# A change to a kernel

A Trainium2 kernel in Tile for eight cores. Each change is traced through the code before it is run; then its result is given, and at the end why.

## The inputs

From the reference program:

~~~python
D_MODEL = 1024
BATCH = 1
SEQ = 2048
DEPTH = 1
PLE_DIM = 256
D_RG = D_MODEL // 2
RG_BLOCKS = 8
RG_BLOCK = D_RG // RG_BLOCKS
CONV_WIDTH = 4
RG_C = 8.0
D_HG = D_MODEL // 2
HG_HEAD_DIM = 128
HG_HEADS = D_HG // HG_HEAD_DIM
HG_CHUNK = 64
D_MIX = D_RG + D_HG
D_IN = 2 * D_RG + 4 * D_HG
EPS = 1e-6
kernel_name = "hymba_style_rglru_hgrn2_block"
_drawn_inputs = setup_float32
def setup_float32(seed: int = 0) -> dict:
    key = jax.random.key(0)
    ks = jax.random.split(key, 20)
    f32 = jnp.float32
    nrm = lambda k, shape, scale: scale * jax.random.normal(k, shape, f32)
    u = jax.random.uniform(ks[10], (DEPTH, D_RG), f32, minval=0.9, maxval=0.999)
    s = u ** (1.0 / RG_C)
    rg_lambda = jnp.log(s) - jnp.log1p(-s)
    return {
        "x": jax.random.normal(ks[0], (BATCH, SEQ, D_MODEL), f32),
        "p": jax.random.normal(ks[1], (DEPTH, BATCH, SEQ, PLE_DIM), f32),
        "norm_mix_w": 1.0 + nrm(ks[2], (DEPTH, D_MODEL), 0.1),
        "w_in": nrm(ks[3], (DEPTH, D_MODEL, D_IN), D_MODEL ** -0.5),
        "conv_w": nrm(ks[4], (DEPTH, CONV_WIDTH, D_RG), CONV_WIDTH ** -0.5),
        "conv_b": nrm(ks[5], (DEPTH, D_RG), 0.01),
        "rg_wa": nrm(ks[6], (DEPTH, RG_BLOCKS, RG_BLOCK, RG_BLOCK), RG_BLOCK ** -0.5),
        "rg_ba": nrm(ks[7], (DEPTH, D_RG), 0.1),
        "rg_wx": nrm(ks[8], (DEPTH, RG_BLOCKS, RG_BLOCK, RG_BLOCK), RG_BLOCK ** -0.5),
        "rg_bx": nrm(ks[9], (DEPTH, D_RG), 0.1),
        "rg_lambda": rg_lambda,
        "hg_lb": nrm(ks[11], (DEPTH + 1, D_HG), 0.1),
        "hg_norm_w": 1.0 + nrm(ks[12], (DEPTH, HG_HEAD_DIM), 0.1),
        "w_out": nrm(ks[13], (DEPTH, D_MIX, D_MODEL), D_MIX ** -0.5),
        "ple_norm_w": 1.0 + nrm(ks[14], (DEPTH, D_MODEL), 0.1),
        "w_ple_gate": nrm(ks[15], (DEPTH, D_MODEL, D_MODEL), D_MODEL ** -0.5),
        "b_ple_gate": nrm(ks[16], (DEPTH, D_MODEL), 0.1),
        "w_ple_proj": nrm(ks[17], (DEPTH, PLE_DIM, D_MODEL), PLE_DIM ** -0.5),
        "final_norm_w": 1.0 + nrm(ks[18], (D_MODEL,), 0.1),
    }
def setup_float32(seed=0):
    import zlib
    import numpy as np
    out = dict(_drawn_inputs(seed))
    spreads = {}
    factors = {'conv_b': 2.691,
     'rg_ba': 8.0,
     'rg_bx': 7.498,
     'hg_lb': 8.0,
     'ple_norm_w': 3.428,
     'b_ple_gate': 3.397}
    for name, (base, spread) in spreads.items():
        noise = np.random.default_rng([zlib.crc32(name.encode()), seed]).standard_normal(out[name].shape)
        drawn = base * np.exp(spread * noise) if base else spread * noise
        out[name] = __import__('jax').numpy.asarray(drawn.astype(out[name].dtype))
    for name, factor in factors.items():
        out[name] = (out[name] * factor).astype(out[name].dtype)
    return out
def setup_inputs():
    return {k: jnp.asarray(v).astype(jnp.bfloat16) for k, v in setup_float32(0).items()}
~~~

## The kernel

This version passes the check below. Parts that the changes do not touch are left out, as marked.

~~~python
import math
import numpy as np
from concourse import bass, mybir
from concourse.libnrt import PhysicalAddress, get_fabric, logical_to_physical_core_id
AF = mybir.ActivationFunctionType
ALU = mybir.AluOpType
AX = mybir.AxisListType
BF = mybir.dt.bfloat16
F32 = mybir.dt.float32
def input_shard_spec():
    return {"p": (None, None, ("core_a", "core_b", "hbm"), None)}
NCOL = 80
# ... lines 13 to 22 left out
def kernel(tc, ins, outs):
    nc = tc.nc
    out = outs[0]
    with tc.sbuf_pool(name="sb", bufs=1) as sb, tc.sbuf_pool(name="wp", bufs=6) as wp, tc.psum_pool(
        name="ps", bufs=1
    ) as ps, tc.manual_schedule(
        engines={mybir.EngineType.PE, mybir.EngineType.Activation, mybir.EngineType.DVE, mybir.EngineType.Pool}
    ):
        _body(tc, nc, ins, out, sb, wp, ps)
def _body(tc, nc, ins, out, sb, wp, ps):
    V, S, G, T = nc.vector, nc.scalar, nc.gpsimd, nc.tensor
    ET = mybir.EngineType
    SHARE = {"tf": "A", "aa": "A", "h2_0": "A", "logf": "B", "uu": "B", "h2_1": "B", "bcs": "C", "y2": "C", "h1_0": "C", "dd": "D", "h1_1": "D", "tr": "xn", "h2w0": "xn", "dg": "F", "h2w1": "F", "m0": "kk", "hn0": "xc", "hn1": "ti", "hT0": "kmT", "hT1": "mlt", "ot0": "q", "hs": "xab", "hl": "D0"}
    def st(shape, dt, name):
        return sb.tile(shape, dt, name=name, tag=SHARE.get(name, name))
    def pj():
        return ps.tile([128, 512], F32, name="pj", tag="pj", bufs=4)
    def sm():
        return ps.tile([128, 512], F32, name="sm", tag="sm", bufs=2)
    def tp():
        return ps.tile([128, 1024], BF, name="tp", tag="tp", bufs=2)
    xs = st([128, 2, 1024], BF, "xs")
    xh = st([3, 1024], BF, "xh")
    psb = st([128, 2, 256], BF, "psb")
    wpj = st([128, 2, 1024], BF, "wpj")
    prow = st([57, 128], BF, "prow")
    tab = st([128, NCOL], F32, "tab")
    fwb = st([128, 1024], BF, "fwb")
    brow = st([1, 1024], BF, "brow")
    ctab = nc.inline_tensor(_core_table(), name="core_table")
    x = ins["x"][0]
    warm = st([128, 1], F32, "warm")
    V.memset(warm[:], 0.0)
    S.activation(out=warm[:], in_=warm[:], func=AF.Exp)
    pid = nc.sync.partition_id()
    for n in range(2):
        nc.sync.dma_start(out=xs[:, n, :], in_=x[bass.ds(pid * 256 + n * 128, 128), :])
    nc.sync.dma_start(out=xh[:], in_=x[bass.ds((pid * 256 + 2045) % 2048, 3), :])
    def rows(eng, lo, n, src):
        eng.dma_start(out=prow[lo : lo + n, :], in_=src)
    ident = st([128, 128], BF, "ident")
    mhalf = st([128, 4], F32, "mhalf")
    wbd = [st([128, 4, 128], BF, nm + "_bd") for nm in ("rg_wa", "rg_wx")]
    rows(S, 0, 8, ins["norm_mix_w"][0].rearrange("(k p) -> k p", p=128))
    rows(S, 8, 16, ins["conv_w"][0].rearrange("j (k p) -> (j k) p", p=128))
    rows(S, 24, 4, ins["conv_b"][0].rearrange("(k p) -> k p", p=128))
    rows(S, 36, 4, ins["rg_lambda"][0].rearrange("(k p) -> k p", p=128))
    rows(G, 40, 8, ins["hg_lb"][:, :].rearrange("a (k p) -> (a k) p", p=128))
    rows(G, 28, 4, ins["rg_ba"][0].rearrange("(k p) -> k p", p=128))
    rows(G, 32, 4, ins["rg_bx"][0].rearrange("(k p) -> k p", p=128))
    rows(G, 48, 1, ins["hg_norm_w"][:, :])
    rows(G, 49, 8, ins["ple_norm_w"][0].rearrange("(k p) -> k p", p=128))
    G.memset(ident[:], 1.0)
    G.affine_select(out=ident[:], in_=ident[:], compare_op=ALU.is_equal, fill=0.0, base=0, pattern=[[-1, 128]], channel_multiplier=1)
    dmy = st([128, 512], BF, "dmy")
    V.memset(dmy[:], 0.0)
    def keep_warm(cnt):
        for _ in range(cnt):
            a = pj()
            T.matmul(a[:], lhsT=dmy[:, 0:128], rhs=dmy[:], start=True, stop=True)
    V.memset(mhalf[:], -0.5)
    V.memset(wbd[0][:], 0.0)
    V.memset(wbd[1][:], 0.0)
    def wchunk(src, eng, gate=False):
        t = wp.tile([128, 8, 512], BF, name="wc", tag="wc")
        if gate:
            V.memset(t[:, 0, 0:1], 0.0)
        eng.dma_start(out=t[:], in_=src.rearrange("(k p) c -> p k c", p=128))
        return t
    w_in = ins["w_in"][0]
    W = {}
    def wload(key, idx):
        W[key] = wchunk(w_in[:, idx * 512 : (idx + 1) * 512], nc.sync)
    wload("f", 3)
    nc.sync.dma_start(out=psb[:], in_=ins["p"][0, 0].rearrange("(b p) d -> p b d", p=128))
    nc.sync.dma_start(out=tab[:], in_=ctab[bass.ds(pid, 1), :].to_broadcast([128, NCOL]))
    wload("xa", 0)
    for nm, t in zip(("rg_wa", "rg_wx"), wbd):
        src = ins[nm][0].rearrange("(b two) i j -> two i b j", two=2)
        for h in range(2):
            nc.sync.dma_start(out=t[h * 64 : h * 64 + 64, :, h * 64 : h * 64 + 64], in_=src[h])
    wload("v", 4)
    wload("q", 2)
    wload("g", 5)
    wload("ga", 1)
    nc.sync.dma_start(out=brow[:], in_=ins["b_ple_gate"][:, :])
    nc.sync.dma_start(out=wpj[:], in_=ins["w_ple_proj"][0].rearrange("(k p) c -> p k c", p=128))
    wo = [wchunk(ins["w_out"][0][:, 0:512], nc.sync)]
    ones_bf = st([128, 128], BF, "ones_bf")
    V.memset(ones_bf[:], 1.0)
    ones_f = st([128, 256], F32, "ones_f")
    V.memset(ones_f[:], 1.0)
    eps_t = st([128, 1], F32, "eps_t")
    V.memset(eps_t[:], 1e-6)
    lnsc = st([128, 1], F32, "lnsc")
    V.memset(lnsc[:], math.log(128.0**-0.5))
    lnhalf = st([128, 1], F32, "lnhalf")
    V.memset(lnhalf[:], math.log(0.5))
    tiny = st([128, 1], F32, "tiny")
    V.memset(tiny[:], 1e-36)
    cmask = st([128, 128], BF, "cmask")
    xT = st([128, 8, 260], BF, "xT")
    xn = st([128, 2, 1024], BF, "xn")
    xhn = st([3, 1024], BF, "xhn")
    junk = st([128, 1024], BF, "junk")
    junk2 = st([128, 1024], BF, "junk2")
    ss = st([128, 4], F32, "ss")
    rs = st([128, 4], F32, "rs")
# ... lines 131 to 140 stand in the diff
    G.affine_select(out=cmask[:], in_=cmask[:], compare_op=ALU.is_ge, fill=0.0, base=0, pattern=[[1, 128]], channel_multiplier=-1)
    PT = st([128, 2, 512], BF, "PT")
    G.memset(PT[:], 0.0)
    pc = st([128, 57], F32, "pc")
    nwb = st([128, 16], BF, "nwb")
    keep_warm(12)
    for n in range(2):
        V.tensor_scalar(xn[:, n, :], xs[:, n, :], rs[:, n : n + 1], None, ALU.mult)
        if n == 0:
            pcp = tp()
            T.transpose(pcp[:, 0:57], prow[:], ident[:57, :57])
            V.tensor_copy(pc[:], pcp[:, 0:57])
            V.tensor_copy(nwb[:, 0:8], pcp[:, 0:8])
# ... lines 154 to 160 stand in the diff
            T.transpose(d[:, kk_ * 128 : kk_ * 128 + 128], src[:, k * 128 : k * 128 + 128], ident[:])
        V.tensor_tensor(dst[:, 0:NV, :], ta[:, 0 : NV * 128].rearrange("p (k t) -> p k t", k=NV), nwb[:, wcol : wcol + NV].unsqueeze(2).to_broadcast([128, NV, 128]), ALU.mult)
        for k in range(NV, 8):
            S.activation(out=dst[:, k, :], in_=tb[:, (k - NV) * 128 : (k - NV) * 128 + 128], func=AF.Copy, scale=pc[:, pcb + k : pcb + k + 1])
    for n in range(2):
        trans_T(xT[:, :, 4 + n * 128 : 132 + n * 128], xn[:, n, :], 0)
        keep_warm(2)
# ... lines 168 to 178 stand in the diff
            for k in range(2):
                T.matmul(a[:], lhsT=pT[:, k, n * 128 : n * 128 + 128], rhs=wpj[:, k, hf * 512 : hf * 512 + 512], start=k == 0, stop=k == 1)
            S.activation(out=pp[:, n, hf * 512 : hf * 512 + 512], in_=a[:], func=AF.Copy, scale=0.5)
    lam = pc[:, 36:40]
    sp1 = st([128, 4], F32, "sp1")
    sp2 = st([128, 4], F32, "sp2")
    sp8n = st([128, 4], F32, "sp8n")
    sp1b = st([128, 4], F32, "sp1b")
    lbm = st([128, 4], F32, "lbm")
    lbe = st([128, 8], F32, "lbe")
    lA = st([128, 4], F32, "lA")
    lAn = st([128, 4], F32, "lAn")
    lB = st([128, 4], F32, "lB")
    hba = st([128, 8], F32, "hba")
    V.tensor_scalar(sp1[:], lam, -1.0, None, ALU.mult)
    V.tensor_tensor(sp2[:], sp1[:], lam, ALU.min)
    V.tensor_scalar(sp1[:], sp1[:], 0.0, None, ALU.max)
    V.tensor_tensor(lbm[:], pc[:, 40:44], pc[:, 44:48], ALU.max)
    V.tensor_tensor(lbe[:, 0:4], pc[:, 40:44], lbm[:], ALU.subtract)
    V.tensor_tensor(lbe[:, 4:8], pc[:, 44:48], lbm[:], ALU.subtract)
    V.tensor_scalar(hba[:], pc[:, 28:36], 0.5, None, ALU.mult)
    S.activation(out=lbe[:], in_=lbe[:], func=AF.Exp)
    S.activation(out=sp2[:], in_=sp2[:], func=AF.Exp)
    def params():
        V.tensor_tensor(lbm[:], lbe[:, 0:4], lbe[:, 4:8], ALU.add)
        V.reciprocal(lbm[:], lbm[:])
        V.tensor_tensor(lB[:], lbe[:, 4:8], lbm[:], ALU.mult)
        V.tensor_scalar(lA[:], lB[:], 0.5, None, ALU.mult)
        V.tensor_scalar(lAn[:], lB[:], -0.5, None, ALU.mult)
        V.tensor_tensor(lB[:], lbe[:, 0:4], lbm[:], ALU.mult)
        V.tensor_tensor(lB[:], lB[:], lA[:], ALU.add)
        V.tensor_copy(nwb[:, 8:16], pc[:, 49:57])
    def proj(key, pair):
        a = pj()
        for i in range(2):
            cb = pair * 2 + i
            for k in range(8):
                T.matmul(a[:, i * 256 : i * 256 + 256], lhsT=W[key][:, k, cb * 128 : cb * 128 + 128], rhs=xT[:, k, 4:260], start=k == 0, stop=k == 7)
# ... lines 217 to 232 stand in the diff
    ti = st([128, 4, 256], BF, "ti")
    trs = st([128, 4], F32, "trs")
    tf = st([128, 4, 256], F32, "tf")
# ... lines 236 to 264 stand in the diff
            cb = 2 * pr + i
            T.matmul(a[:, i * 256 : i * 256 + 256], lhsT=wbd[gi][:, cb, :], rhs=xc[:, cb, :], start=True, stop=True)
        for i in range(2):
            cb = 2 * pr + i
            if gi == 0:
# ... lines 270 to 327 stand in the diff
    ya = st([128, 4, 256], BF, "ya")
    m0 = st([128, 4, 128], F32, "m0")
    m01 = st([128, 4, 128], BF, "m01")
    m01a = st([128, 4, 128], F32, "m01a")
    ex1 = st([128, 8, 33], F32, "ex1")
    rx1 = st([128, 8, 33], F32, "rx1")
    ex1b = ex1[:].bitcast(BF)
    rx1b = rx1[:].bitcast(BF)
    ex2 = st([128, 8, 64], BF, "ex2")
    rx2 = st([128, 8, 64], BF, "rx2")
    exL = st([128, 4], F32, "exL")
    rxL = st([128, 8, 4], F32, "rxL")
    exH = st([128, 4], F32, "exH")
# ... lines 341 to 370 stand in the diff
        V.tensor_tensor(tmp[:], rxL[:].rearrange("p i b -> p b i").unsqueeze(2).to_broadcast([128, 4, 8, 8]), mm.unsqueeze(1).to_broadcast([128, 4, 8, 8]), ALU.mult)
        V.tensor_reduce(wr[:], tmp[:], AX.X, ALU.add)
# ... lines 373 to 390 stand in the diff
        gs = st([128, 4, 256], BF, "gs")
# ... lines 392 to 416 stand in the diff
                T.matmul(a[:, h * 128 + 64 : h * 128 + 128], lhsT=km[:, 2 * h + n, :], rhs=qm[:, 2 * h + n, 64:128], start=True, stop=True)
                T.matmul(a[0:64, h * 128 : h * 128 + 64], lhsT=km[:, 2 * h + n, 0:64], rhs=qm[:, 2 * h + n, 0:64], start=True, stop=True)
            av = a[:].rearrange("p (h c) -> p h c", h=4)
# ... lines 420 to 435 stand in the diff
                S.activation(out=junk[:, 0:128], in_=o[:, h * 128 : h * 128 + 128], func=AF.Square, scale=128.0**-0.5, accum_out=v[:, h : h + 1])
# ... lines 437 to 450 stand in the diff
            ons.append(on)
        def yb_block(n):
            t0 = tp()
            for h in range(4):
                T.transpose(t0[:, h * 128 : h * 128 + 128], ons[n][:, h * 128 : h * 128 + 128], ident[:])
            V.scalar_tensor_tensor(yb[:, n], t0[:, 0:512].rearrange("p (h c) -> p h c", h=4), pc[:, 48:49], gs[:, :, n * 128 : n * 128 + 128], ALU.mult, ALU.mult)
        acc = {}
        def wout(n, hf, part):
            if part == 0:
                acc[n, hf] = pj()
            a = acc[n, hf]
            for k in range(4):
# ... lines 463 to 479 stand in the diff
        def h1_adds(n):
            h1, sst = h1s[n], ssts[n]
            for hf in range(2):
                V.tensor_tensor(h1[:, hf * 512 : hf * 512 + 512], acc[n, hf][:], xs[:, n, hf * 512 : hf * 512 + 512], ALU.add)
                S.activation(out=junk[:, 0:512], in_=h1[:, hf * 512 : hf * 512 + 512], func=AF.Square, scale=1.0 / 32.0, accum_out=sst[:, hf : hf + 1])
        def h1_norm(n):
            h1, sst, rst = h1s[n], ssts[n], rsts[n]
            G.tensor_scalar(rst[:, 0:1], sst[:, 0:1], sst[:, 1:2], 1e-6, ALU.add, ALU.add)
            G.tensor_tensor(rst[:, 0:1], rst[:, 0:1], mhalf[:, 0:1], ALU.pow)
            hn = st([128, 1024], BF, f"hn{n}")
            V.tensor_scalar(hn[:], h1[:], rst[:, 0:1], None, ALU.mult)
            return hn
        def h1_block(n):
            h1_adds(n)
            return h1_norm(n)
        def tr_block(n, hn):
            hT = st([128, 8, 128], BF, f"hT{n}")
            trans_T(hT, hn, 8)
            return hT
        def gate_mm(n, hf, hT, quarters=1, lo=0, hi=None):
            res = []
            w = 512 // quarters
            for qd in range(lo, quarters if hi is None else hi):
                a = pj()
                T.matmul(a[:, 0:w], lhsT=ones_bf[0:1, :], rhs=brow[:, hf * 512 + qd * w : hf * 512 + qd * w + w], start=True, stop=False)
                for k in range(8):
                    T.matmul(a[:, 0:w], lhsT=hT[:, k, :], rhs=wg[hf][:, k, qd * w : qd * w + w], start=False, stop=k == 7)
                res.append(a)
            return res
        def h1p(n):
            G.tensor_tensor(h1s[n][:], h1s[n][:], pp[:, n, :], ALU.add)
        def fin(n, hf, res):
            h1, h2, sst = h1s[n], h2s[n], ssts[n]
            w = 512 // len(res)
            for qd, a in enumerate(res):
                cs = slice(hf * 512 + qd * w, hf * 512 + qd * w + w)
                tg = sb.tile([128, 512], BF, name="tg", tag="tg", bufs=2)
                S.activation(out=tg[:, 0:w], in_=a[:, 0:w], func=AF.Tanh, scale=0.5)
                g2 = sb.tile([128, 512], BF, name="g2", tag="g2", bufs=2)
                V.tensor_tensor(g2[:, 0:w], tg[:, 0:w], pp[:, n, cs], ALU.mult)
                V.tensor_tensor(h2[:, cs], g2[:, 0:w], h1[:, cs], ALU.add)
                S.activation(out=junk[:, 0:w], in_=h2[:, cs], func=AF.Square, scale=1.0 / 32.0, accum_out=sst[:, 2 + hf + qd : 3 + hf + qd])
        def outp(n):
            h2, sst, rst = h2s[n], ssts[n], rsts[n]
            G.tensor_scalar(rst[:, 1:2], sst[:, 2:3], sst[:, 3:4], 1e-6, ALU.add, ALU.add)
# ... lines 525 to 544 stand in the diff
                r = arm.logical % 8
                p0 = PhysicalAddress.from_phys(logical_to_physical_core_id(arm.logical - r, 0))
                if r:
                    mask = fab.get_dma_mask(pa.rid, int(pa.se_id), p0.rid, int(p0.se_id))
                    for pc_ in range(pieces):
                        ps_ = slice(pc_ * w, pc_ * w + w)
                        sem = cc.sems[sb0 + pc_ * 2 + (0 if r < 4 else 1)]
                        cc.remote_dma(full[ps_, r - 1, n, :], ot[ps_, :], remote_sem=sem, pid=p0.pnc, routing_id=p0.rid, dma_engine_mask=mask)
                else:
                    cc.wait_entry_barrier(synchronizes=[full[:, :, n, :]])
                    nc.sync.dma_start(out=oblk[:, 0, :], in_=ot[:])
                    for pc_ in range(pieces):
                        ps_ = slice(pc_ * w, pc_ * w + w)
                        cc.wait_inc(cc.sems[sb0 + pc_ * 2], 3 * 16, acquire=[full[ps_, 0:3, n, :]])
# ... lines 559 to 586 stand in the diff
        a11 = gate_mm(1, 1, hT1, 2)
        fin(1, 0, a10)
        fin(1, 1, a11)
        ot1 = outp(1)
        send(1, ot1)
~~~

## The check

Each version is built for the chip and then run in the instruction-level simulator with its race detector on. The run must end, and the outputs must be finite and agree with the reference within bounds. A version can fail by a data race, a semaphore race, a deadlock, NaN or inf, wrong values, a read of memory that it has not written, or a refusal by the build. The simulator fills memory that was never written with NaN and refuses most reads of bytes that still belong to an earlier tile. Tile gives a tile its slot at its first write; tiles of one tag take their slots in the order in which the code first writes them, while other ready work may be reordered; a deadlock over slots is found when the kernel is built. The race detector takes semaphore waits and drains, with what follows from them, as order. Queue order serves between TensorE's matmuls and transposes, except in the row-tile case below; on another engine it does not order a compute instruction's write after an earlier compute instruction's read, whatever the distance. It also counts as data races, when nothing orders them, two engines on one PSUM bank and 32-partition quadrant, reads included; two matmuls from different row tiles of one tiling mode into one bank and quadrant; and two Pool instructions in which different Q7 cores both read or both write the same 16 partitions, the cores being counted from each operand's start partition. A wait on an engine's compute instruction covers its earlier compute instructions. Most reads of SBUF or PSUM bytes last written under another tensor's name are refused, padding included.

## Change 1, to the kernel above

~~~diff
--- before.py
+++ after.py
@@ -131,10 +131,12 @@
     def rstd(dst, src, np_):
         G.tensor_scalar(dst, src, 1.0 / 1024.0, 1e-6, ALU.mult, ALU.add)
         G.tensor_tensor(dst, dst, mhalf[:np_, 0:1], ALU.pow)
-    S.activation(out=junk[:], in_=xs[:, 0, :], func=AF.Square, accum_out=ss[:, 0:1])
-    rstd(rs[:, 0:1], ss[:, 0:1], 128)
-    V.tensor_tensor_reduce(out=junk2[:], in0=xs[:, 1, :], in1=xs[:, 1, :], op0=ALU.mult, op1=ALU.add, scale=1.0, scalar=0.0, accum_out=ss[:, 1:2])
-    rstd(rs[:, 1:2], ss[:, 1:2], 128)
+    ss2 = st([128, 4], F32, "ss2")
+    for n in range(2):
+        S.activation(out=junk[:, 0:512], in_=xs[:, n, 0:512], func=AF.Square, scale=1.0 / 32.0, accum_out=ss[:, n : n + 1])
+        V.tensor_tensor_reduce(out=junk2[:, 0:512], in0=xs[:, n, 512:1024], in1=xs[:, n, 512:1024], op0=ALU.mult, op1=ALU.add, scale=1.0 / 1024.0, scalar=0.0, accum_out=ss2[:, n : n + 1])
+        G.tensor_scalar(rs[:, n : n + 1], ss[:, n : n + 1], ss2[:, n : n + 1], 1e-6, ALU.add, ALU.add)
+        G.tensor_tensor(rs[:, n : n + 1], rs[:, n : n + 1], mhalf[:, 0:1], ALU.pow)
     S.activation(out=junk[:3, :], in_=xh[:], func=AF.Square, accum_out=ss[:3, 2:3])
     rstd(rs[:3, 2:3], ss[:3, 2:3], 3)
     G.memset(cmask[:], 1.0)
@@ -154,7 +156,8 @@
     NV = 5
     def trans_T(dst, src, wcol):
         pcb = 0 if wcol == 0 else 49
-        ta, tb = tp(), tp()
+        ta = tp()
+        tb = ps.tile([128, 1024], BF, name="tb", tag="sm", bufs=2)
         for k in range(8):
             d = ta if k < NV else tb
             kk_ = k if k < NV else k - NV
@@ -168,11 +171,6 @@
     V.tensor_scalar(xhn[:], xh[:], rs[:3, 2:3], None, ALU.mult)
     pT = st([128, 2, 256], BF, "pT")
     pp = st([128, 2, 1024], BF, "pp")
-    t0 = tp()
-    for k in range(2):
-        for n in range(2):
-            T.transpose(t0[:, k * 256 + n * 128 : k * 256 + n * 128 + 128], psb[:, n, k * 128 : k * 128 + 128], ident[:])
-    ppt = t0
     def ppmm(n):
         for hf in range(2):
             a = pj()
@@ -217,16 +215,19 @@
         return a
     def c2(a):
         return a[:].rearrange("p (c t) -> p c t", c=2)
-    t0 = tp()
-    t0v = t0[:, 0:32].rearrange("p (k t) -> p k t", k=8)
-    for k in range(8):
-        T.transpose(t0v[:, k, 0:3], xhn[:, k * 128 : k * 128 + 128], ident[:3, :3])
-    V.scalar_tensor_tensor(xT[:, :, 1:4], t0v[:, :, 0:3], tab[:, 0:1], nwb[:, 0:8].unsqueeze(2).to_broadcast([128, 8, 3]), ALU.mult, ALU.mult)
+    def halo():
+        t0 = tp()
+        t0v = t0[:, 0:32].rearrange("p (k t) -> p k t", k=8)
+        for k in range(8):
+            T.transpose(t0v[:, k, 0:3], xhn[:, k * 128 : k * 128 + 128], ident[:3, :3])
+        V.scalar_tensor_tensor(xT[:, :, 1:4], t0v[:, :, 0:3], tab[:, 0:1], nwb[:, 0:8].unsqueeze(2).to_broadcast([128, 8, 3]), ALU.mult, ALU.mult)
+        t1 = tp()
+        for k in range(2):
+            for n in range(2):
+                T.transpose(t1[:, k * 256 + n * 128 : k * 256 + n * 128 + 128], psb[:, n, k * 128 : k * 128 + 128], ident[:])
+        return t1
     params()
-    V.tensor_copy(pT[:], ppt[:, 0:512].rearrange("p (k t) -> p k t", k=2))
     dg = st([128, 16, 128], BF, "dg")
-    for i in range(16):
-        V.tensor_scalar(dg[:, i, :], ident[:], pc[:, 8 + i : 9 + i], None, ALU.mult)
     xc = st([128, 4, 256], BF, "xc")
     xab = st([128, 4, 260], BF, "xab")
     tr = st([128, 4, 256], F32, "tr")
@@ -236,29 +237,53 @@
     kk = st([128, 4, 256], BF, "kk")
     logf = st([128, 4, 256], F32, "logf")
     bcs = st([128, 4, 256], F32, "bcs")
+    dd = st([128, 8, 128], F32, "dd")
+    bmid = st([128, 8], F32, "bmid")
+    e1 = st([128, 8, 128], BF, "e1")
+    e2 = st([128, 8, 128], BF, "e2")
+    vv = st([128, 2, 512], BF, "vv")
+    km = e2
+    kkv = kk[:].rearrange("p h (n t) -> p (h n) t", n=2)
+    bv = bcs[:].rearrange("p h (n t) -> p (h n) t", n=2)
     for pr in range(2):
         a = proj("f", pr)
         S.activation(out=tf[:, 2 * pr : 2 * pr + 2, :], in_=c2(a), func=AF.Tanh, scale=0.5)
-    for h in range(4):
+        if pr == 0:
+            t1 = halo()
+            V.tensor_copy(pT[:], t1[:, 0:512].rearrange("p (k t) -> p k t", k=2))
+    for i in range(16):
+        V.tensor_scalar(dg[:, i, :], ident[:], pc[:, 8 + i : 9 + i], None, ALU.mult)
+    def lnf(h):
         S.activation(out=logf[:, h, :], in_=tf[:, h, :], func=AF.Ln, scale=lA[:, h : h + 1], bias=lB[:, h : h + 1])
         G.tensor_scalar(kk[:, h, :], tf[:, h, :], lAn[:, h : h + 1], lA[:, h : h + 1], ALU.mult, ALU.add)
-    S.activation(out=sp2[:], in_=sp2[:], func=AF.Ln, bias=1.0)
-    S.activation(out=warm[:], in_=warm[:], func=AF.Exp)
-    for cb in range(4):
+    def scanf(h):
+        V.tensor_tensor_scan(bcs[:, h, :], ones_f[:], logf[:, h, :], 0.0, ALU.mult, ALU.add)
+    def xaproj(cb):
         a = pj()
         for k in range(8):
             T.matmul(a[:, 0:259], lhsT=W["xa"][:, k, cb * 128 : cb * 128 + 128], rhs=xT[:, k, 1:260], start=k == 0, stop=k == 7)
         V.tensor_copy(xab[:, cb, 0:259], a[:, 0:259])
-        V.tensor_tensor_scan(bcs[:, cb, :], ones_f[:], logf[:, cb, :], 0.0, ALU.mult, ALU.add)
-    for pr in range(2):
+    def conv(pr):
         a = sm()
         for i in range(2):
             cb = 2 * pr + i
             for j in range(4):
                 T.matmul(a[:, i * 256 : i * 256 + 256], lhsT=dg[:, 4 * j + cb, :], rhs=xab[:, cb, j : j + 256], start=j == 0, stop=j == 3)
+        return a
+    def xcevac(pr, a):
         for i in range(2):
             cb = 2 * pr + i
             S.activation(out=xc[:, cb, :], in_=a[:, i * 256 : i * 256 + 256], func=AF.Identity, bias=pc[:, 24 + cb : 25 + cb])
+    def ddh(hh):
+        o4 = slice(hh * 4, hh * 4 + 4)
+        V.tensor_copy(bmid[:, o4], bv[:, o4, 63])
+        V.tensor_tensor(dd[:, o4, :], bv[:, o4, :], bmid[:, o4].unsqueeze(2).to_broadcast([128, 4, 128]), ALU.subtract)
+    def e2h(hh):
+        o4 = slice(hh * 4, hh * 4 + 4)
+        S.activation(out=e2[:, o4, :], in_=dd[:, o4, :], func=AF.Exp, scale=-1.0)
+    def kmh(hh):
+        o4 = slice(hh * 4, hh * 4 + 4)
+        V.tensor_tensor(km[:, o4, :], kkv[:, o4, :], e2[:, o4, :], ALU.mult)
     def gates(pr, gi):
         a = sm()
         for i in range(2):
@@ -270,58 +295,70 @@
                 S.activation(out=tr[:, cb, :], in_=a[:, i * 256 : i * 256 + 256], func=AF.Tanh, scale=0.5, bias=hba[:, cb : cb + 1], accum_out=trs[:, cb : cb + 1])
             else:
                 S.activation(out=ti[:, cb, :], in_=a[:, i * 256 : i * 256 + 256], func=AF.Tanh, scale=0.5, bias=hba[:, 4 + cb : 5 + cb])
-    vv = st([128, 2, 512], BF, "vv")
-    def vproj(n):
-        a = pj()
-        for k in range(8):
+    def vmm(a, n, klo, khi):
+        for k in range(klo, khi):
             T.matmul(a[:], lhsT=xT[:, k, 4 + n * 128 : 132 + n * 128], rhs=W["v"][:, k, :], start=k == 0, stop=k == 7)
-        return a
+    for h in range(4):
+        lnf(h)
+    S.activation(out=sp2[:], in_=sp2[:], func=AF.Ln, bias=1.0)
+    xaproj(0)
+    scanf(0)
+    xaproj(1)
+    scanf(1)
+    ddh(0)
+    ca = conv(0)
+    xaproj(2)
+    scanf(2)
+    xaproj(3)
+    scanf(3)
+    xcevac(0, ca)
+    ca = conv(1)
+    ddh(1)
+    S.activation(out=warm[:], in_=warm[:], func=AF.Exp)
+    e2h(0)
+    xcevac(1, ca)
+    e2h(1)
     V.tensor_tensor(sp1b[:], sp1[:], sp2[:], ALU.add)
     V.tensor_scalar(sp8n[:], sp1b[:], -4.0, None, ALU.mult)
-    dd = st([128, 8, 128], F32, "dd")
-    bmid = st([128, 4, 2], F32, "bmid")
-    e1 = st([128, 8, 128], BF, "e1")
-    e2 = st([128, 8, 128], BF, "e2")
-    bv = bcs[:].rearrange("p h (n t) -> p h n t", n=2)
-    V.tensor_copy(bmid[:], bv[:, :, :, 63])
-    for hh in range(2):
-        o4 = slice(hh * 4, hh * 4 + 4)
-        V.tensor_tensor(dd[:, o4, :], bcs[:].rearrange("p h (n t) -> p (h n) t", n=2)[:, o4, :], bmid[:].rearrange("p h n -> p (h n)")[:, o4].unsqueeze(2).to_broadcast([128, 4, 128]), ALU.subtract)
-        S.activation(out=e2[:, o4, :], in_=dd[:, o4, :], func=AF.Exp, scale=-1.0)
-    km = e2
-    kkv = kk[:].rearrange("p h (n t) -> p (h n) t", n=2)
-    V.tensor_tensor(km[:, 0:4, :], kkv[:, 0:4, :], e2[:, 0:4, :], ALU.mult)
+    kmh(0)
     fac = st([128, 7, 4], F32, "fac")
-    V.tensor_tensor(fac[:, 0, :], bcs[:, :, 255], bmid[:, :, 0], ALU.subtract)
-    V.tensor_tensor(fac[:, 1, :], bcs[:, :, 255], bmid[:, :, 1], ALU.subtract)
-    V.tensor_copy(fac[:, 2, :], bmid[:, :, 0])
-    V.tensor_copy(fac[:, 3, :], bmid[:, :, 1])
-    V.tensor_tensor(fac[:, 4, :], bcs[:, :, 127], bmid[:, :, 0], ALU.subtract)
-    V.tensor_tensor(fac[:, 6, :], bmid[:, :, 1], bcs[:, :, 127], ALU.subtract)
+    bm2 = bmid[:].rearrange("p (h n) -> p h n", n=2)
+    V.tensor_tensor(fac[:, 0, :], bcs[:, :, 255], bm2[:, :, 0], ALU.subtract)
+    V.tensor_tensor(fac[:, 1, :], bcs[:, :, 255], bm2[:, :, 1], ALU.subtract)
+    V.tensor_copy(fac[:, 2, :], bm2[:, :, 0])
+    V.tensor_copy(fac[:, 3, :], bm2[:, :, 1])
+    V.tensor_tensor(fac[:, 4, :], bcs[:, :, 127], bm2[:, :, 0], ALU.subtract)
+    V.tensor_tensor(fac[:, 6, :], bm2[:, :, 1], bcs[:, :, 127], ALU.subtract)
     V.tensor_copy(fac[:, 5, :], bcs[:, :, 255])
-    V.tensor_tensor(km[:, 4:8, :], kkv[:, 4:8, :], e2[:, 4:8, :], ALU.mult)
-    av0 = vproj(0)
+    kmh(1)
+    av0 = pj()
+    vmm(av0, 0, 0, 4)
+    gates(0, 0)
+    vmm(av0, 0, 4, 8)
+    gates(1, 0)
     S.activation(out=fac[:], in_=fac[:], func=AF.Exp)
-    for pr in range(2):
-        gates(pr, 0)
     t0 = tp()
     for i in range(8):
         T.transpose(t0[:, i * 128 : i * 128 + 128], km[:, i, :], ident[:])
     kmT = st([128, 8, 128], BF, "kmT")
+    V.tensor_copy(vv[:, 0, :], av0[:])
     V.tensor_copy(kmT[:], t0[:].rearrange("p (i t) -> p i t", i=8))
-    V.tensor_copy(vv[:, 0, :], av0[:])
+    av1 = pj()
+    vmm(av1, 1, 0, 4)
+    gates(0, 1)
+    vmm(av1, 1, 4, 8)
+    gates(1, 1)
     M = []
     def mstate(n, m):
         for h in range(4):
             T.matmul(m[:, h * 128 : h * 128 + 128], lhsT=kmT[:, 2 * h + n, :], rhs=vv[:, n, h * 128 : h * 128 + 128], start=True, stop=True)
         M.append(m)
-    for pr in range(2):
-        gates(pr, 1)
     mstate(0, ps.tile([128, 512], F32, name="m0ps", tag="tp", bufs=2))
-    av1 = vproj(1)
     y2 = st([128, 4, 256], F32, "y2")
     ty = y2
     ix = ti
+    ix2 = st([128, 4, 256], BF, "ix2")
+    ixc = st([128, 4], F32, "ixc")
     aa = st([128, 4, 256], F32, "aa")
     mlt = st([128, 4, 256], BF, "mlt")
     uu = st([128, 4, 256], BF, "uu")
@@ -341,30 +378,31 @@
     rxH = st([128, 8, 4], F32, "rxH")
     full = st([128, 7, 2, 1024], BF, "full")
     groups = [list(range(8))]
-    with tc.collective(replica_groups=groups, shared_outs=[rx1[:], rx2[:], rxL[:], rxH[:], full[:]], sems=16) as cc:
+    with tc.collective(replica_groups=groups, shared_outs=[rx1[:], rx2[:], rxL[:], rxH[:], full[:]], sems=20) as cc:
         V.scalar_tensor_tensor(exL[:], trs[:], 256.0, sp8n[:], ALU.add, ALU.mult)
         V.scalar_tensor_tensor(y2[:], tr[:], 1.0, sp1b[:].unsqueeze(2).to_broadcast([128, 4, 256]), ALU.add, ALU.mult)
-        V.tensor_tensor(m0[:], M[0][:].rearrange("p (h v) -> p h v", h=4), fac[:, 0, :].unsqueeze(2).to_broadcast([128, 4, 128]), ALU.mult)
-        V.scalar_tensor_tensor(ix[:], ti[:], 1.0, xc[:], ALU.add, ALU.mult)
         V.tensor_copy(vv[:, 1, :], av1[:])
+        aq = [proj("q", 0)]
+        mstate(1, sm())
+        aq.append(proj("q", 1))
         inc = cc.remote_dma_broadcast_einops(rxL[:], exL[:], remote_sem=cc.sems[2], repeat="R p f -> S p R f")
         cc.wait_inc(cc.sems[2], inc, acquire=[rxL[:]])
         S.activation(out=aa[:], in_=y2[:], func=AF.Exp, scale=-4.0)
         S.activation(out=ty[:], in_=y2[:], func=AF.Tanh, scale=2.0)
-        for h in range(4):
-            S.activation(out=m01a[:, h, :], in_=M[0][:, h * 128 : h * 128 + 128], func=AF.Copy, scale=fac[:, 4, h : h + 1])
-            G.tensor_scalar(m01[:, h, :], m01a[:, h, :], fac[:, 6, h : h + 1], None, ALU.mult)
         lns = ty
         S.activation(out=lns[:], in_=ty[:], func=AF.Ln, bias=tiny[:])
         S.activation(out=mlt[:], in_=lns[:], func=AF.Exp, scale=0.5, bias=lnhalf[:])
-        mstate(1, sm())
-        aq = [proj("q", 0), proj("q", 1)]
+        V.tensor_tensor(m0[:], M[0][:].rearrange("p (h v) -> p h v", h=4), fac[:, 0, :].unsqueeze(2).to_broadcast([128, 4, 128]), ALU.mult)
+        V.scalar_tensor_tensor(ix[:], ti[:], 1.0, xc[:], ALU.add, ALU.mult)
         for h in range(4):
             V.scalar_tensor_tensor(ex1b[:, 2 * h : 2 * h + 2, 0:64], M[1][:, h * 128 : h * 128 + 128].rearrange("p (v c) -> p v c", v=2), fac[:, 1, h : h + 1], m0[:, h, :].rearrange("p (v c) -> p v c", v=2), ALU.mult, ALU.add)
         V.tensor_copy(ex1[:, :, 32].rearrange("p (h v) -> p h v", v=2), fac[:, 5, :].unsqueeze(2).to_broadcast([128, 4, 2]))
         inc = cc.remote_dma_broadcast_einops(rx1[:], ex1[:], remote_sem=cc.sems[0], rearrange="R p S f -> S p R f")
         cc.wait_inc(cc.sems[0], inc, acquire=[rx1[:]])
         wo.append(wchunk(ins["w_out"][0][:, 512:1024], nc.sync, gate=True))
+        V.scalar_tensor_tensor(ix2[:], aa[:], 1.0, ix[:], ALU.add, ALU.mult)
+        V.scalar_tensor_tensor(ixc[:], aa[:, :, 0], tab[:, 0:1], ix[:, :, 0], ALU.mult, ALU.mult)
+        V.tensor_tensor(ix2[:, :, 0], ixc[:], ix[:, :, 0], ALU.add)
         tmp = st([128, 4, 8, 8], F32, "tmp")
         mm = tab[:, 8:72].rearrange("p (j i) -> p j i", j=8)
         wr = st([128, 4, 8], F32, "wr")
@@ -373,18 +411,24 @@
         V.tensor_tensor(wr[:], wr[:], tab[:, 72:80].unsqueeze(1).to_broadcast([128, 4, 8]), ALU.add)
         S.activation(out=wr[:], in_=wr[:], func=AF.Exp)
         S.activation(out=e1[:], in_=dd[:], func=AF.Exp, bias=lnsc[:])
+        V.tensor_scalar(mlt[:, :, 0], mlt[:, :, 0], tab[:, 0:1], tab[:, 1:2], ALU.mult, ALU.add)
+        V.tensor_tensor(uu[:], ix2[:], mlt[:], ALU.mult)
+        hs = st([128, 4, 256], BF, "hs")
+        hl = st([128, 4, 256], F32, "hl")
+        for cb in range(4):
+            V.tensor_tensor_scan(hl[:, cb, :], aa[:, cb, :], uu[:, cb, :], 0.0, ALU.mult, ALU.add)
+        V.tensor_copy(exH[:], hl[:, :, 255])
+        inc = cc.remote_dma_broadcast_einops(rxH[:], exH[:], remote_sem=cc.sems[3], repeat="R p f -> S p R f")
+        cc.wait_inc(cc.sems[3], inc, acquire=[rxH[:]])
         sch = st([128, 8, 64], F32, "sch")
-        def prefix(lo, hi):
-            for c in range(lo, hi):
-                V.scalar_tensor_tensor(sch[:, c + 1, :], sch[:, c, :], rx1[:, c, 32:33], rx1b[:, c, 0:64], ALU.mult, ALU.add)
         V.memset(sch[:, 0, :], 0.0)
-        prefix(0, 7)
+        for c in range(7):
+            V.scalar_tensor_tensor(sch[:, c + 1, :], sch[:, c, :], rx1[:, c, 32:33], rx1b[:, c, 0:64], ALU.mult, ALU.add)
         V.tensor_copy(ex2[:], sch[:])
         inc = cc.remote_dma_broadcast_einops(rx2[:], ex2[:], remote_sem=cc.sems[1], rearrange="R p S f -> S p R f")
         cc.wait_inc(cc.sems[1], inc, acquire=[rx2[:]])
-        V.scalar_tensor_tensor(mlt[:], aa[:], 1.0, mlt[:], ALU.add, ALU.mult)
-        V.tensor_scalar(mlt[:, :, 0], mlt[:, :, 0], tab[:, 0:1], tab[:, 1:2], ALU.mult, ALU.add)
-        V.tensor_tensor(uu[:], ix[:], mlt[:], ALU.mult)
+        wg = [wchunk(ins["w_ple_gate"][0][:, i * 512 : (i + 1) * 512], nc.sync, gate=True) for i in range(2)]
+        nc.sync.dma_start(out=fwb[:], in_=ins["final_norm_w"][:].unsqueeze(0).to_broadcast([128, 1024]))
         S0 = st([128, 2, 4, 128], BF, "S0")
         sin = rx2[:].rearrange("p (h v) c -> p h (v c)", v=2)
         q = st([128, 4, 256], BF, "q")
@@ -392,25 +436,25 @@
         ga = st([128, 4, 256], BF, "ga")
         for pr in range(2):
             S.activation(out=q[:, 2 * pr : 2 * pr + 2, :], in_=c2(aq[pr]), func=AF.Silu)
+        for h in range(4):
+            S.activation(out=m01a[:, h, :], in_=M[0][:, h * 128 : h * 128 + 128], func=AF.Copy, scale=fac[:, 4, h : h + 1])
+            G.tensor_scalar(m01[:, h, :], m01a[:, h, :], fac[:, 6, h : h + 1], None, ALU.mult)
         qm = e1
         V.tensor_tensor(qm[:], q[:].rearrange("p h (n t) -> p (h n) t", n=2), e1[:], ALU.mult)
-        hs = st([128, 4, 256], BF, "hs")
-        hl = st([128, 4, 256], F32, "hl")
-        for cb in range(4):
-            V.tensor_tensor_scan(hl[:, cb, :], aa[:, cb, :], uu[:, cb, :], 0.0, ALU.mult, ALU.add)
-        V.tensor_copy(exH[:], hl[:, :, 255])
-        inc = cc.remote_dma_broadcast_einops(rxH[:], exH[:], remote_sem=cc.sems[3], repeat="R p f -> S p R f")
-        cc.wait_inc(cc.sems[3], inc, acquire=[rxH[:]])
-        wg = [wchunk(ins["w_ple_gate"][0][:, i * 512 : (i + 1) * 512], nc.sync, gate=True) for i in range(2)]
-        nc.sync.dma_start(out=fwb[:], in_=ins["final_norm_w"][:].unsqueeze(0).to_broadcast([128, 1024]))
         for pr in range(2):
-            a = proj("g", pr)
-            S.activation(out=gs[:, 2 * pr : 2 * pr + 2, :], in_=c2(a), func=AF.Silu)
-        a = proj("ga", 0)
-        S.activation(out=ga[:, 0:2, :], in_=c2(a), func=AF.Silu)
+            a = proj("ga", pr)
+            S.activation(out=ga[:, 2 * pr : 2 * pr + 2, :], in_=c2(a), func=AF.Silu)
+        a = proj("g", 0)
+        S.activation(out=gs[:, 0:2, :], in_=c2(a), func=AF.Silu)
         for h in range(4):
             S.activation(out=S0[:, 0, h, :], in_=sin[:, h, :], func=AF.Copy, scale=fac[:, 2, h : h + 1])
-        ppmm(0)
+        V.tensor_tensor(wr[:], wr[:], rxH[:].rearrange("p i b -> p b i"), ALU.mult)
+        hin = st([128, 4], F32, "hin")
+        V.tensor_reduce(hin[:], wr[:], AX.X, ALU.add)
+        def ya_block(cb):
+            V.tensor_tensor_scan(hs[:, cb, :], aa[:, cb, :], uu[:, cb, :], hin[:, cb : cb + 1], ALU.mult, ALU.add)
+            V.tensor_tensor(ya[:, cb, :], hs[:, cb, :], ga[:, cb, :], ALU.mult)
+        ya_block(0)
         for n in range(2):
             a = pj()
             for h in range(4):
@@ -420,16 +464,21 @@
             pv = PT[:, n, :].rearrange("p (h c) -> p h c", h=4)
             V.tensor_tensor(pv[:, :, 64:128], av[:, :, 64:128], cmask[:, 64:128].unsqueeze(1).to_broadcast([128, 4, 64]), ALU.mult)
             V.tensor_tensor(pv[0:64, :, 0:64], av[0:64, :, 0:64], cmask[0:64, 0:64].unsqueeze(1).to_broadcast([64, 4, 64]), ALU.mult)
+        a = proj("g", 1)
+        S.activation(out=gs[:, 2:4, :], in_=c2(a), func=AF.Silu)
         for h in range(4):
-            V.scalar_tensor_tensor(S0[:, 1, h, :], sin[:, h, :], fac[:, 3, h : h + 1], m01[:, h, :], ALU.mult, ALU.add)
-        ppmm(1)
+            V.tensor_scalar(S0[:, 1, h, :], sin[:, h, :], fac[:, 3, h : h + 1], None, ALU.mult)
+        ya_block(1)
         yb = st([128, 2, 4, 128], BF, "yb")
         os_, hsq, ons = [], [], []
         for n in range(2):
             o = sm()
             for h in range(4):
-                T.matmul(o[:, h * 128 : h * 128 + 128], lhsT=PT[:, n, h * 128 : h * 128 + 128], rhs=vv[:, n, h * 128 : h * 128 + 128], start=True, stop=False)
-                T.matmul(o[:, h * 128 : h * 128 + 128], lhsT=qm[:, 2 * h + n, :], rhs=S0[:, n, h, :], start=False, stop=True)
+                oh = o[:, h * 128 : h * 128 + 128]
+                T.matmul(oh, lhsT=PT[:, n, h * 128 : h * 128 + 128], rhs=vv[:, n, h * 128 : h * 128 + 128], start=True, stop=False)
+                if n:
+                    T.matmul(oh, lhsT=qm[:, 2 * h + n, :], rhs=m01[:, h, :], start=False, stop=False)
+                T.matmul(oh, lhsT=qm[:, 2 * h + n, :], rhs=S0[:, n, h, :], start=False, stop=True)
             os_.append(o)
             v = sb.tile([128, 4], F32, name="hsq", tag="hsq", bufs=2)
             for h in range(4):
@@ -437,14 +486,6 @@
             G.tensor_scalar(v[:], v[:], 1e-6, None, ALU.add)
             G.tensor_tensor(v[:], v[:], mhalf[:], ALU.pow)
             hsq.append(v)
-        a = proj("ga", 1)
-        S.activation(out=ga[:, 2:4, :], in_=c2(a), func=AF.Silu)
-        V.tensor_tensor(wr[:], wr[:], rxH[:].rearrange("p i b -> p b i"), ALU.mult)
-        hin = st([128, 4], F32, "hin")
-        V.tensor_reduce(hin[:], wr[:], AX.X, ALU.add)
-        def ya_block(cb):
-            V.tensor_tensor_scan(hs[:, cb, :], aa[:, cb, :], uu[:, cb, :], hin[:, cb : cb + 1], ALU.mult, ALU.add)
-            V.tensor_tensor(ya[:, cb, :], hs[:, cb, :], ga[:, cb, :], ALU.mult)
         def on_block(n):
             on = sb.tile([128, 512], BF, name="on", tag="on", bufs=2)
             V.tensor_tensor(on[:].rearrange("p (h v) -> p h v", h=4), os_[n][:].rearrange("p (h v) -> p h v", h=4), hsq[n][:].unsqueeze(2).to_broadcast([128, 4, 128]), ALU.mult)
@@ -463,17 +504,15 @@
                 l = ya[:, k, n * 128 : n * 128 + 128] if part == 0 else yb[:, n, k, :]
                 kk_ = k + 4 * part
                 T.matmul(a[:], lhsT=l, rhs=wo[hf][:, kk_, :], start=kk_ == 0, stop=kk_ == 7)
-        ya_block(0)
-        ya_block(1)
+        ya_block(2)
+        ya_block(3)
         on_block(0)
-        ya_block(2)
         on_block(1)
-        ya_block(3)
         fab = get_fabric()
         h1s, h2s, ssts, rsts = [], [], [], []
         for n in range(2):
             h1s.append(st([128, 1024], F32, f"h1_{n}"))
-            h2s.append(st([128, 1024], F32, f"h2_{n}"))
+            h2s.append(st([128, 1024], BF, f"h2_{n}"))
             ssts.append(st([128, 5], F32, f"sst{n}"))
             rsts.append(st([128, 2], F32, f"rst{n}"))
         hTs = []
@@ -525,20 +564,17 @@
             if True:
                 G.tensor_tensor(rst[:, 1:2], rst[:, 1:2], sst[:, 4:5], ALU.add)
             G.tensor_tensor(rst[:, 1:2], rst[:, 1:2], mhalf[:, 0:1], ALU.pow)
-            h2w = st([128, 1024], F32, f"h2w{n}")
+            ot = st([128, 1024], BF, f"ot{n}")
+            h2w = st([128, 1024], BF, f"h2w{n}")
             for hf in range(2):
                 cs = slice(hf * 512, hf * 512 + 512)
                 V.tensor_tensor(h2w[:, cs], h2[:, cs], fwb[:, cs], ALU.mult)
-            ot = st([128, 1024], BF, f"ot{n}")
-            c0 = 0 if n == 0 else 384
-            if c0:
-                S.activation(out=ot[:, 0:c0], in_=h2w[:, 0:c0], func=AF.Copy, scale=rst[:, 1:2])
-            V.tensor_scalar(ot[:, c0:1024], h2w[:, c0:1024], rst[:, 1:2], None, ALU.mult)
+            V.tensor_scalar(ot[:], h2w[:], rst[:, 1:2], None, ALU.mult)
             return ot
         def send(n, ot):
-            pieces = 2 if n == 0 else 4
+            pieces = 4
             w = 128 // pieces
-            sb0 = 4 if n == 0 else 8
+            sb0 = 4 + 8 * n
             oblk = out[0].rearrange("(r n p) d -> n p r d", r=8, n=2)[n]
             for arm in tc.SwitchCoreId(n=128, engines=[ET.Pool, ET.SP]):
                 pa = arm.pa
@@ -559,28 +595,30 @@
                         cc.wait_inc(cc.sems[sb0 + pc_ * 2 + 1], 4 * 8, acquire=[full[ps_, 3:7, n, :]])
                         nc.sync.dma_start(out=oblk[ps_, 1:8, :], in_=full[ps_, :, n, :])
         wout(0, 0, 0)
+        wout(0, 1, 0)
         yb_block(0)
-        wout(0, 1, 0)
+        wout(1, 0, 0)
+        wout(0, 0, 1)
         yb_block(1)
-        wout(0, 0, 1)
         wout(0, 1, 1)
         h1_adds(0)
         hn0 = h1_norm(0)
-        wout(1, 0, 0)
         wout(1, 0, 1)
+        wout(1, 1, 0)
+        ppmm(0)
         hT0 = tr_block(0, hn0)
-        wout(1, 1, 0)
         wout(1, 1, 1)
         h1_adds(1)
         h1p(0)
         a00 = gate_mm(0, 0, hT0)
         hn1 = h1_norm(1)
+        a01 = gate_mm(0, 1, hT0, 2, 0, 1)
         fin(0, 0, a00)
-        a01 = gate_mm(0, 1, hT0, 2, 0, 1)
+        ppmm(1)
         hT1 = tr_block(1, hn1)
         a01 += gate_mm(0, 1, hT0, 2, 1, 2)
+        fin(0, 1, a01)
         h1p(1)
-        fin(0, 1, a01)
         a10 = gate_mm(1, 0, hT1)
         ot0 = outp(0)
         send(0, ot0)
~~~

### Trace

1. Hunks in order.
- Norm statistics: `ss2` is new. Each row block is split between Scalar and Vector, with Pool combining the halves.
- `trans_T`: `tb` moves from tag `tp` to tag `sm`.
- The `psb` transposes and the halo move into `halo()`, called after projection f0. The `dg` build moves later.
- HGRN front end: helpers `lnf`, `scanf`, `xaproj`, `conv`, `ddh`, `e2h`, `kmh`; `bmid` becomes flat [128, 8]; the v projection is split by k.
- Collective: `sems=20`, new `ix2` and `ixc`. The q projections and `mstate(1)` come earlier. rxH is sent before rx2.
- The `m01` product becomes a third matmul. `ya_block`, `ppmm`, `wout` and gate calls are reordered.
- `h2`, `h2w` become BF. `send` uses 4 pieces and `sb0 = 4 + 8 * n`.

2. Statistics. Scalar squares x/32 over columns 0:512, giving x²/1024. Vector sums the other 512 with `scale=1.0 / 1024.0`. Pool does `ss + ss2 + 1e-6`, then pow -0.5, so the mean square is complete. Is the Pool form legal? An AP scalar with an immediate is the shape that `h1_norm` uses. `mhalf` is memset earlier, and only columns 0 and 1 of `ss2` are read, both written. `rstd` stays for the 3-row halo on `ss[:3, 2:3]`. Closed.

3. PSUM tag `tp`, 2 slots. The sequence is pcp, ta0, ta1, halo t0, t1, km transposes, m0ps, yb0, yb1, ta of hT0, ta of hT1. t1 takes the slot of ta1, released by the `dst[:, 0:NV, :]` multiply before it on Vector. m0ps takes that of t1, released by the pT copy. yb1 needs m0ps gone; its readers are `m0` on Vector and the four `m01a` on Scalar, all issued before `yb_block`. No cycle.

4. PSUM tag `sm`, 2 slots. The sequence is tb0, tb1, conv0, conv1, four gates, M1, o0, o1, tb of hT0, tb of hT1. `gates(0, 0)` needs conv0 released by `xcevac(0, ca)`, which precedes it on Scalar. M1 takes the slot of gates(0,1), freed by the `ti` Tanh. o1 takes M1's slot, freed by the `ex1b` writes. The tb of hT0 follows `on_block(0)`. `tb` is 1024 BF, 2 KiB, one bank, the same as 512 F32.

5. PSUM tag `pj`, 4 slots. From av0: av0, av1, aq0, aq1, ga0, ga1, g0, attention 0, attention 1, g1. ga0 reuses av0, freed by the vv copy; g0 reuses aq0, freed by the q Silu, which is ahead on Scalar; g1 reuses ga1.
The output phase has wout(0,0), (0,1), (1,0), (1,1) all live. `ppmm(0)` then needs two banks: those of acc[0,*], read by `h1_adds(0)`, which is issued before it and whose last matmuls `wout(0, 1, 1)` are also before it. a00 and the first half of a01 need two of the four banks of ppmm(0) and acc[1,*], freed by the Scalar copies in `ppmm(0)` and by `h1_adds(1)`, also earlier. `ppmm(1)` takes the other two of these; the second a01 half reuses a00, whose Tanh is in `fin(0, 0, a00)` above. a10 follows `fin(0, 1, a01)`. No deadlock over slots.

6. Do interleaved groups damage each other? `vmm(av0, 0, 0, 4)`, then gates, then k 4..7. av0 is a pj bank and the gates are in sm banks. The PSUM page of the Trainium skill limits a `first_mm` clear to its own bank, so av0's partial sum survives. In o, each 128-column group ends before the next start=True; the added `rhs=m01` matmul has start=False between the first and last. Closed.

7. Halo and projections. f0 reads `xT[:, k, 4:260]`; halo writes columns 1:4 and the first `xaproj` reads 1:260 afterwards. Conv j=3 reads xab 3:259, inside the 259 copied. `pT` takes k*256+n*128 from t1, matching `pT[:, k, n*128]`. dg has all 16 written before conv(0).

8. Scan pieces. `ddh(0)` covers (h n) 0..3, that is heads 0 and 1, after scanf(0) and scanf(1); `ddh(1)` covers heads 2 and 3 after scanf(3). Flat index 2h+n agrees with `bm2`. All seven rows of `fac` are written before its Exp. tf is read by the lnf calls on Scalar and Pool before `aa` takes tag A; bcs is last read by fac before `y2` takes C; kk by kmh before `m0`; xab by conv before `hs`.

9. The RG-LRU factor. Old: uu = ix·((aa+1)·mlt), with column 0 equal to ix·((aa+1)·mlt·t0 + t1). New: ix2 = (aa+1)·ix, column 0 = aa·t0·ix + ix, and mlt column 0 = mlt·t0 + t1. With t0=1, t1=0 it is (aa+1)·ix·mlt, and with t0=0 it is ix·t1. Both agree if t0 is 0 or 1 and t1 is 0 at t0=1. The table's lines are left out, but a halo mask in `tab[:, 0:1]` fits that. `ixc` is written before the column-0 update, and `ix2` before both. No input is left unwritten.

10. Split of S0[1]. Old: qm·(sin·fac3 + m01). New: qm·m01 + qm·(sin·fac3). `m01` is written by Pool before the o loop. Equal up to rounding.

11. Collectives. The order is rxL (sem 2), rx1 (0), rxH (3), rx2 (1), the same on all cores. Could rxH wait for something that rx2 supplies? exH needs hl, from aa and uu, both local. ex2 needs rx1, already sent. Each core sends before it waits. The `wr` product with rxH follows its wait. Send semaphores: n=0 uses 4..11, n=1 uses 12..19, so 20 suffice without overlap with 0..3. The quarter size w=32 is what n=1 used already.

12. Weight slots, 6 of them. f, xa, v, q, g, ga, then wo0, wo1, wg0, wg1 take those of f, xa, v, q. The gated Vector memsets of wg come after the last matmul of q and v in code. No wait points backwards.

13. Tail. `h1p(0)` follows ppmm(0) and `hn0`; `h1p(1)` follows ppmm(1) and `hn1`, and precedes every fin(1). Does `h2` in BF hurt? Square still accumulates into F32 `sst`; h2, h2w and ot each round once at about 2^-9, small for a bf16 output. ot0 in tag q is 2 KiB on both sides, and q is last read by qm.

14. Space: the growth is ix2 at 2 KiB and two tiny tiles. A rough sum near 192 KiB stays well under the 208 KiB that the SBUF page of the Trainium skill gives for trn2.

15. Weighing. No fault found. The riskiest new access is `ppmm(0)` taking pj banks while four wout groups are live; `h1_adds(0)` standing before it closes that. The residual doubt is the added bf16 rounding and the unseen table. The forecast is that the version passes.

Verdict before the run: it passes the check (chance of passing: 85 in 100).

### Result

The version passed the check.

## Why change 1 passed

A near version read memory that it had not written, or went out of bounds:

~~~text
concourse.bass_interp.WorkerFailure: Worker process crashed during simulation: 1 (exit code 1), 2 (exit code 1), 3 (exit code 1), 4 (exit code 1), 5 (exit code 1), 6 (exit code 1), 7 (exit code 1), 8 (exit code 1)
Worker 1 raised RuntimeError: Attempt to read data for sbuf tensor vv_311 (id: 71) accessed memory that's uninitialized
(The other workers' errors are in this exception's `raised`, and on stderr.)
~~~

From that version to this one:

~~~diff
--- before.py
+++ after.py
@@ -355,7 +355,4 @@
         M.append(m)
     mstate(0, ps.tile([128, 512], F32, name="m0ps", tag="tp", bufs=2))
-    aq = [proj("q", 0)]
-    mstate(1, sm())
-    aq.append(proj("q", 1))
     y2 = st([128, 4, 256], F32, "y2")
     ty = y2
@@ -386,4 +383,7 @@
         V.scalar_tensor_tensor(y2[:], tr[:], 1.0, sp1b[:].unsqueeze(2).to_broadcast([128, 4, 256]), ALU.add, ALU.mult)
         V.tensor_copy(vv[:, 1, :], av1[:])
+        aq = [proj("q", 0)]
+        mstate(1, sm())
+        aq.append(proj("q", 1))
         inc = cc.remote_dma_broadcast_einops(rxL[:], exL[:], remote_sem=cc.sems[2], repeat="R p f -> S p R f")
         cc.wait_inc(cc.sems[2], inc, acquire=[rxL[:]])
~~~

The near version broke at the second half of `vv`. `vv` is written in two copies: `V.tensor_copy(vv[:, 0, :], av0[:])` and `V.tensor_copy(vv[:, 1, :], av1[:])`. The call `mstate(1, sm())` issues four matmuls with `rhs=vv[:, n, h * 128 : h * 128 + 128]` for n=1, so it reads the second half.

In this version the copy from `av1` is the line directly above `aq = [proj("q", 0)]` and `mstate(1, sm())`. The read is therefore traced after a write of the same bytes, and Tile derives the Vector-to-TensorE wait from that.

In the near version the same three `aq`/`mstate(1, sm())` lines stood right after `mstate(0, ...)`, ahead of the collective block that holds the copy. Dependencies follow the order of the code, so the four matmuls had no earlier write of `vv[:, 1, :]` to wait for. All eight workers crashed, and worker 1 named `vv_311` as "uninitialized". The message names the tensor and not the instruction; of the lines that differ only `mstate(1, sm())` reads `vv`, and `mstate(0, ...)` reads only the half already copied, so `mstate(1, sm())` is the reader.

The rule comes from the check and the message: most reads of SBUF or PSUM need their write earlier in the code.

On a chip. No chip run of this version is shown, and a pass in the simulator leaves that open.

The trace in hindsight. The forecast was right, but no step tested the order that decided the near version. Step 4 notes only that M1 takes a slot "freed by the `ti` Tanh", and step 5 only that av0, the bank of the other half, is "freed by the vv copy"; neither asks whether `vv[:, 1, :]` is written before `mstate(1, sm())`.

Step 1 is true in "`mstate(1)` come earlier": the call now precedes the Scalar exponentials of the collective block. The step omits that the call still follows the `av1` copy.

Step 15 names `ppmm(0)` as riskiest; the near version's run points to `vv`. Steps 9 and 14 rested on the unseen table and a rough space sum; the pass settles the table for these inputs in the simulator, and that the kernel fits.

To carry over. When matmuls are moved earlier across a block boundary, list each operand slice they read and find its write above the new place, half by half where a tile is filled in several copies.
